# A change to a kernel

A Trainium2 kernel in raw Bass. Each change is traced through the code before it is run; then its result is given, and at the end why.

## The inputs

From the reference program:

~~~python
D_MODEL = 1024
BATCH = 1
SEQ = 512
DEPTH = 1
DA_HEADS = 8
DA_DH = 64
DA_QK = DA_HEADS * 2 * DA_DH
DA_V = DA_HEADS * 2 * DA_DH
DA_QBLOCK = 128
ROPE_THETA = 10000.0
GDN_HEADS = 8
GDN_DK = 128
GDN_DV = 128
GDN_QK = GDN_HEADS * GDN_DK
GDN_VW = GDN_HEADS * GDN_DV
GDN_CONV_DIM = 2 * GDN_QK + GDN_VW
CONV_K = 5
GDN_CHUNK = 64
N_EXPERTS = 16
EXPERT_FF = 2048
CAP_FACTOR = 2
NORM_EPS = 1e-6
IN_WIDTH = 2 * DA_QK + DA_V + GDN_CONV_DIM + GDN_VW + 4 * GDN_HEADS + 2 * D_MODEL
CHUNK = 64
BAND_PREV = 8
BAND = (BAND_PREV + 1) * CHUNK
REL_CLIP = 256
N_REL = REL_CLIP + CHUNK
W_A = D_MODEL // 2
HEAD_A = 64
H_A = W_A // HEAD_A
W_B = D_MODEL // 2
HEAD_B = 64
H_B = W_B // HEAD_B
DECAY_LORA = 64
A_LORA = 64
GATE_LORA = 128
D_FF = 4 * D_MODEL
ATT_COLS = 3 * W_A
RWKV_COLS = 3 * W_B + DECAY_LORA + A_LORA + GATE_LORA
GATE_COLS = 2 * D_MODEL
IN_COLS = ATT_COLS + RWKV_COLS + GATE_COLS
RMS_EPS = 1e-6
GN_EPS = HEAD_B * 1e-5
NEG_INF = -1e30
def setup_inputs(seed=0):
    out = dict(first_inputs(seed))
    for name, value in second_inputs(seed + 1).items():
        if name != "x":
            out[name + "_2"] = value
    return out
def setup_inputs(seed=0):
    import zlib
    import numpy as np
    out = dict(_drawn_inputs(seed))
    spreads = {}
    factors = {'gdn_norm_w': 3.597,
     'lambda_q1': 3.628,
     'lambda_k1': 8.0,
     'subln_w': 2.994,
     'norm2_w': 2.814,
     'lambda_k2': 2.856}
    for name, (base, spread) in spreads.items():
        noise = np.random.default_rng([zlib.crc32(name.encode()), seed]).standard_normal(out[name].shape)
        drawn = base * np.exp(spread * noise) if base else spread * noise
        out[name] = __import__('jax').numpy.asarray(drawn.astype(out[name].dtype))
    for name, factor in factors.items():
        out[name] = (out[name] * factor).astype(out[name].dtype)
    return out
~~~

## The kernel

This version passes the check below. Parts that the changes do not touch are left out, as marked.

~~~python
import math
from contextlib import ExitStack
import numpy as np
import concourse.bass as bass
from concourse import mybir
F32 = mybir.dt.float32
F32R = mybir.dt.float32r
ALU = mybir.AluOpType
ACT = mybir.ActivationFunctionType
AX = mybir.AxisListType
P = 128
T = 512
TC = T // P
D = 1024
DC = D // P
EPS = 1e-6
AH = 8
# ... lines 18 to 42 left out
for _name, _w in (("ident", P), ("ones", P), ("upto", P), ("from", P), ("cos", T), ("sin", T),
# ... lines 44 to 48 left out
def shape_constants():
# ... lines 50 to 54 left out
    put("ident", np.eye(P))
# ... lines 56 to 94 left out
CHAINS = (
# ... lines 96 to 113 left out
    "qk_proj 16, iv_c32_0 16, ro_logits 1, iv_c32_3 8, up_proj 32",
    "qk_rot 16, ab_turned 1, ro_turned 2, dn_proj 23",
    "v_proj 16, iv_c16_0 2, mo_gathered 18, eg2_proj 6",
    "ab_proj 2, b_qk 8, iv_c32_2 8, up_hi 32",
    "ab_cum 1, iv_rows0 16, mo_hturned 32, b_v 8, iv_c16_2 1, up_lo 32",
# ... lines 119 to 124 stand in the diff
    "gn_turned 16, iv_mm2 12",
    "gd_gram 16, r_proj 14",
    "ot_high 2, r_low 8",
    "sc_y0 8, s_rhs 4",
    "sc_y1 8, s_sa 4",
# ... lines 130 to 143 left out
    "qk_raw 16, ab_rows 1, ro_exp 1, m2_tanh 16",
# ... lines 145 to 149 left out
    "at_exp 64, iv_c32_1 16, mo_tanh 32, eg2_done 6, pn1_ln 2",
    "at_pt 32, iv_c16_1 2, mo_y 32, pn1_r 1",
    "an_sq 8, iv_rows1 16, mo_selt 16, pn1_sq 4",
# ... lines 153 to 180 left out
    "ab_t 2, iv_zero1 4, r_halves 7",
    "ab_abs 1, iv_pt1 8, r_prev 14",
    "ab_sp 2, iv_sel 2, r_shift 14",
    "ab_g 1, gd_neg 4, r_sig 9",
    "ab_gcc 2, gd_qdec 8, t_cum 4",
# ... lines 186 to 197 stand in the diff
    "gc_tap 96, mo_start 4",
    "gc_silu 24, mo_pair 15",
    "gn_ss 16, mo_sel 56",
    "gn_q 2, t_norm 4",
# ... lines 202 to 238 left out
M_X = (M_SMALL + 1846) // 8 * 8
# ... lines 240 to 244 left out
M_DYN = M_HI + 2 * SLOT
# ... lines 246 to 248 left out
def build_program(nc, a):
    ctx = ExitStack()
    with ctx:
        sbuf_at = (nc.sbuf_base + 127) // 128 * 128
        S = nc.alloc_sbuf_tensor_at("S", [P, M_END], F32, offset=sbuf_at)
        PS = ctx.enter_context(nc.psum_tensor("PS", [P, 8, 512], F32))
        sems = {}
        def sem(name):
            first = CHAIN_OF.get(name, (name, 0))[0]
            if first not in sems:
                sems[first] = ctx.enter_context(nc.semaphore(first))
            return sems[first]
        def count(name, value):
            return sem(name), value + CHAIN_OF.get(name, (name, 0))[1]
        def at(off, *shape):
            n = 1
            for s in shape:
                n *= s
            v = S[:, off:off + n]
            if len(shape) == 2:
                v = v.rearrange("p (a b) -> p a b", a=shape[0])
            elif len(shape) == 3:
                v = v.rearrange("p (a b c) -> p a b c", a=shape[0], b=shape[1])
            return v
# ... lines 273 to 290 left out
        def spread(col, n):
            return col.unsqueeze(2).to_broadcast([P, col.shape[1], n])
        def every(m, k):
            return m.unsqueeze(1).to_broadcast([P, k, m.shape[1]])
        def grid(v, k):
            return v.rearrange("p (a b) -> p a b", a=k)
        ident, ones = const("ident"), const("ones")
        X = at(M_X, TC, D)
# ... lines 299 to 322 left out
        GC = small(2, TC, 8)
# ... lines 324 to 330 left out
        GCT = diag[:, 0, :]
# ... lines 332 to 407 left out
        def norm_act(act, tag, ready, weight, first=None):
            act.activation(warm, eps, ACT.Ln).then_inc(sem(tag + "_ln"), 1)
            for tc in range(TC):
# ... lines 411 to 415 left out
                act.activation(HT[:, 2 * tc:2 * tc + 2, :], grid(X[:, tc, :], 2), ACT.Square,
                               accum_out=ss[:, tc:tc + 1]).then_inc(sem(tag + "_sq"), 1)
            act.wait_ge(*count(tag + "_sq", TC))
            act.activation(lnv, ss, ACT.Ln, bias=eps, scale=1.0 / D).then_inc(sem(tag + "_ln"), 1)
            act.wait_ge(*count(tag + "_ln", 2))
            act.activation(rs, lnv, ACT.Exp, scale=-0.5).then_inc(sem(tag + "_r"), 1)
# ... lines 422 to 425 left out
        def first_features_act(act):
# ... lines 427 to 431 left out
            for tc in range(TC):
                act.wait_ge(*count(f"x_in{tc}", 16))
                act.activation(SQ1[:, tc, :], X[:, tc, :], ACT.Square, accum_out=ss[:, tc:tc + 1]).then_inc(sem("n1_sq"), 1)
            act.wait_ge(*count("n1_sq", TC))
            act.activation(lnv, ss, ACT.Ln, bias=eps, scale=1.0 / D).then_inc(sem("n1_ln"), 1)
            act.wait_ge(*count("n1_ln", 2))
            act.activation(rs, lnv, ACT.Exp, scale=-0.5).then_inc(sem("n1_r"), 1)
        def first_features_pe(pe):
            pe.wait_ge(*count("ident_in", 16))
            for tc in range(TC):
                pe.wait_ge(*count(f"x_in{tc}", 16))
                for dc in range(DC):
                    mm = pe.transpose(PS[:, dc, block_of(tc)], X[:, tc, dc * P:(dc + 1) * P], ident)
# ... lines 445 to 462 left out
        def norm_dve(dve, tag):
            dve.wait_ge(*count(tag + "_r", 1))
            for tc in range(TC):
                dve.tensor_scalar(diag[:, tc, :], ident, rs[:, tc:tc + 1], None, ALU.mult)\
# ... lines 467 to 472 left out
        def paired(tc, dc):
            o = 256 * (dc // 2) + dc % 2
            return X[:, tc, o:256 * (dc // 2 + 1):2]
        def norm_pe(pe, tag):
            pe.wait_ge(*count(tag + "_dg", TC))
            for dc in range(DC):
                for tc in range(TC):
                    mm = pe.matmul(PS[:, norm_bank(tag, dc), tc * P:(tc + 1) * P], X[:, tc, dc * P:(dc + 1) * P],
                                   diag[:, tc, :], start=True, stop=True)
                mm.then_inc(sem(tag + "_tp"), 1)
        def keep_busy(pe, bank, n, width=256):
            for _ in range(n):
                pe.matmul(PS[:, bank, 0:width], ident, const("mask4")[:, 0:width], start=True, stop=True)
        def keep_warm(pe, bank, n):
            for _ in range(n):
                pe.matmul(PS[:, bank, 256:512], ident, const("mask4")[:, 0:256], start=True, stop=True)
# ... lines 489 to 531 left out
        OA = at(M_DYN + 12288, TC, D)
        A0 = M_DYN + 20480
        qk_raw = [at(A0 + o, T) for o in (0, 512, 2048, 2560)]
        qk_turned = at(A0 + 3072, 2, T)
        qk_tmp = at(A0 + 1024, 2, T)
# ... lines 537 to 543 stand in the diff
        coef = at(A0 + 6288, 32)
# ... lines 545 to 551 stand in the diff
        OT = QT
        QK = [QT[:, h, :] for h in range(8)] + [KT[:, h, :] for h in range(8)]
        A_STEPS = AH * TC
        A_SCALE = 64 ** -0.5
        def attention_pe(pe):
# ... lines 557 to 588 left out
            pe.wait_ge(*count("v_done", 8))
            pe.wait_ge(*count("ab_g", 1))
            pe.wait_ge(*count("ab_copied", 1))
            pe.matmul(PS[:, 4, 0:64], const("upto"), Gd.rearrange("p a b -> p (a b)"), start=True, stop=True)
            pe.matmul(PS[:, 4, 64:128], const("from"), Gd.rearrange("p a b -> p (a b)"), start=True, stop=True)
# ... lines 594 to 605 stand in the diff
                                   start=True, stop=True)
# ... lines 607 to 627 stand in the diff
                if s < A_STEPS:
# ... lines 629 to 635 stand in the diff
                if s >= 3:
                    values(s - 3)
            pe.wait_ge(*count("at_exp", 2 * A_STEPS))
        def heads_out_pe(pe):
            for h in range(AH):
# ... lines 641 to 643 left out
                for tc in range(TC):
                    mm = pe.transpose(PS[:, 4 + h % 2, tc * P:(tc + 1) * P], OA[:, tc, h * P:(h + 1) * P], ident)
                mm.then_inc(sem("an_turned"), 1)
        def attention_pool(pool):
            for kind, n in (("qk", 8), ("v", 4)):
# ... lines 649 to 654 stand in the diff
            act.wait_ge(*count("lam_sum", 1))
            act.activation(lam_e, lam_e, ACT.Exp).then_inc(sem("lam_exp"), 1)
            act.wait_ge(*count("ab_abs", 1))
            act.activation(nexp_a, row("a_log"), ACT.Exp).then_inc(sem("ab_exp"), 1)
            act.activation(tmp16b, tmp16, ACT.Exp, scale=-1.0).then_inc(sem("ab_exp"), 1)
            act.wait_ge(*count("ab_exp", 2))
            act.activation(tmp16b, tmp16b, ACT.Ln, bias=1.0).then_inc(sem("ab_ln"), 1)
            act.activation(BETA, ab[:, :, 16:32], ACT.Tanh, scale=0.5).then_inc(sem("ab_ln"), 1)
        def attention_act(act):
            for p in range(16):
                if p % 2 == 0 and p:
                    split_act(act, after(("qk", p // 2)) or ("v", 0))
# ... lines 667 to 678 stand in the diff
            for j in range(4):
                half, kh = divmod(j, 2)
                split_act(act, after(("v", j)) if j < 3 else ("g", 0, 0))
                if j == 2:
                    act.wait_ge(*count("ab_proj", 1))
# ... lines 684 to 692 left out
            act.activation(NEG_EG, GC, ACT.Exp).then_inc(sem("ab_decays"), 1)
            act.activation(GL, GLAST, ACT.Exp).then_inc(sem("ab_decays"), 1)
            act.wait_ge(*count("ab_kd", 2))
            act.activation(KD, KD, ACT.Exp).then_inc(sem("ab_decays"), 1)
            def exps(i):
                act.wait_ge(*count("at_negmax", i + 1))
# ... lines 699 to 732 stand in the diff
            split_act(act, ("g", 0, 1))
            act.wait_ge(*count("prepared", 4))
            for h in range(AH):
                act.wait_ge(*count("an_turned", h + 1))
# ... lines 737 to 740 left out
        def lambda_dve(dve):
# ... lines 742 to 750 left out
            dve.tensor_reduce(lam_e, lam_p, AX.X, ALU.add).then_inc(sem("lam_sum"), 1)
        def attention_dve(dve):
# ... lines 753 to 758 left out
            for p in range(16):
                dve.wait_ge(*count("qk_raw", p + 1))
                dve.tensor_tensor(QK[p], qk_raw[p % 4], const("cos"), ALU.mult).then_inc(sem("qk_cos"), 1)
# ... lines 762 to 788 left out
            dve.tensor_copy(GC[:, 0, :, :], cum[:, 0, :, 0:8]).then_inc(sem("ab_gcc"), 1)
            dve.tensor_copy(GC[:, 1, :, :], cum[:, 1, :, 8:16]).then_inc(sem("ab_gcc"), 1)
# ... lines 791 to 793 left out
            for d in range(2):
                dve.tensor_tensor(KD[:, d, :, :], GLAST[:, :, 8 * d:8 * d + 8], GC[:, d, :, :], ALU.subtract)\
                    .then_inc(sem("ab_kd"), 1)
            dve.wait_ge(*count("ab_decays", 1))
            dve.tensor_scalar(NEG_EG, NEG_EG, -1.0, None, ALU.mult).then_inc(sem("ab_done"), 1)
# ... lines 799 to 810 stand in the diff
                dve.wait_ge(*count("at_rcp", i + 1))
                dve.scalar_tensor_tensor(coef[:, i:i + 1], sums[:, i, 0:1], nlam, rcp[:, i, 1:2],
                                         ALU.mult, ALU.mult).then_inc(sem("at_coef"), 1)
                dve.wait_ge(*count("at_coef", i + 1))
                if i >= 2:
# ... lines 816 to 834 stand in the diff
                dve.tensor_tensor(o, o, spread(ors[:, :, h], P), ALU.mult).then_inc(sem("an_scaled"), 1)
        RAW = at(M_DYN, 12, T)
        TOK = at(M_DYN + 6144, 12, T)
        XTD = [at(M_DYN + 12288 + 2048 * d, HG, T) for d in range(2)]
# ... lines 839 to 854 left out
        def block_of(c):
            return slice(c * P, (c + 1) * P)
# ... lines 857 to 873 left out
        def write_select(pool, t):
            return pool.tensor_copy(select_rows(t).rearrange("p r (b j) -> p r b j", b=8),
                                    ident.rearrange("p (b r) -> p r b", r=HALF).unsqueeze(3)
                                    .to_broadcast([P, HALF, 8, HALF]))
# ... lines 878 to 1024 left out
        def inv_step_dve(dve, w, n, i):
# ... lines 1026 to 1033 left out
            dve.tensor_tensor(tmp, rows[:, :, s], w["W"][:, :, r:r + 1].to_broadcast([P, 16, m]), ALU.mult)\
# ... lines 1035 to 1037 left out
        def inv_wide_dve(dve, w, n):
            l = w["l"]
            dve.wait_ge(*count(f"iv_step{l}", 31 * (n + 1)))
            for i in range(2):
                dve.tensor_tensor(w["XT32"][:, :, HALF * i:HALF * i + HALF], w["W"],
                                  const("par")[:, i:i + 1].unsqueeze(2).to_broadcast([P, 16, HALF]), ALU.mult)\
# ... lines 1044 to 1078 left out
        def inv_lt_pool(pool, w, n):
            mask = const("lev_f" if w["forward"] else "lev_b")
            pool.tensor_tensor(units(w["LT"]), units(w["PT"]), mask.unsqueeze(1).unsqueeze(1).to_broadcast([P, HG, TC, P]), ALU.mult)\
# ... lines 1082 to 1088 left out
        def group_pe(pe, gr):
            def to_tokens(gi):
# ... lines 1091 to 1093 left out
                for c in range(TC):
                    mm = pe.transpose(PS[:, 2 + gi % 2, block_of(c)], RAW[:, gi % 12, block_of(c)], ident)
# ... lines 1096 to 1117 left out
        def turn_back_pe(pe, gr, places):
            for i in places:
                pe.wait_ge(*count("gn_scaled", 8 * gr + i + 1))
                if i == 0:
                    pe.wait_ge(*count("an_ot", AH))
# ... lines 1123 to 1125 left out
                for c in range(TC):
                    mm = pe.transpose(PS[:, 4 + i % 2, block_of(c)], TOK[:, BACK[i], block_of(c)], ident)
# ... lines 1128 to 1133 left out
        def group_act(act, gr):
# ... lines 1135 to 1142 left out
            for j in range(12):
# ... lines 1144 to 1158 left out
                if j == 11:
                    act.wait_ge(*count("gn_ss", 8 * (gr + 1)))
                    act.activation(rnorm_l, rnorm, ACT.Ln, bias=eps).then_inc(sem("gn_ln"), 1)
                    act.wait_ge(*count("gn_ln", gr + 1))
                    act.activation(rnorm, rnorm_l, ACT.Exp, scale=-0.5).then_inc(sem("gn_r"), 1)
# ... lines 1164 to 1166 left out
                for d, hl in {6: ((0, 0),), 7: ((0, 1), (0, 2)), 8: ((0, 3),), 9: ((1, 0), (1, 1)), 10: ((1, 2), (1, 3))}.get(j, ()):
                    act.wait_ge(*count("gd_neg", 2 * gr + d + 1))
                    for c in range(TC):
                        e = DE[d][:, hl, block_of(c)]
                        mm = act.activation(e, e, ACT.Exp, bias=NGC[:, d, c, HG * gr + hl:HG * gr + hl + 1])
# ... lines 1172 to 1180 left out
        def group_dve(dve, gr):
            def sum_squares(j):
                n = 8 * gr + j
                dve.wait_ge(*count("gn_sq", n + 1))
                dve.tensor_reduce(rnorm[:, j, :], grid(SQ[:, j % 2, :], TC), AX.X, ALU.add).then_inc(sem("gn_ss"), 1)
# ... lines 1186 to 1190 left out
            for j in range(12):
                gi = 12 * gr + j
                tile = 8 * (j // 4) + HG * gr + j % 4
                if j == 11:
                    sum_squares(7)
# ... lines 1196 to 1206 left out
                if 4 <= j < 11:
                    sum_squares(j - 4)
# ... lines 1209 to 1224 left out
        def beta_of(d, h):
            return BETA[:, :, 8 * d + h:8 * d + h + 1].to_broadcast([P, TC, P])
# ... lines 1227 to 1248 left out
        def heads_pe(pe, gr):
# ... lines 1250 to 1255 left out
            for i in range(2):
                pe.wait_ge(*count("gc_silu", 12 * gr + 11 + i))
                for c in range(TC):
                    mm = pe.transpose(PS[:, 6 + i, block_of(c)], RAW[:, 10 + i, block_of(c)], ident)
# ... lines 1260 to 1286 left out
        def heads_act(act, gr):
# ... lines 1288 to 1296 left out
            for d in range(2):
                act.wait_ge(*count(f"gd_erows{d}", 16 * (gr + 1)))
                act.activation(decayed(d), decayed(d), ACT.Exp).then_inc(sem("gd_eg"), 1)
# ... lines 1300 to 1451 left out
                        dve.tensor_copy(q["S"], PS[:, 4 * d + 3, :]).then_inc(sem(f"sc_state{d}"), 1)
                        continue
                    dve.tensor_tensor(grid(q["S"], HG), grid(q["S"], HG), beta_col(GL, d, c, gr), ALU.mult)\
                        .then_inc(sem(f"sc_faded{d}"), 1)
                    dve.wait_ge(*count(f"sc_faded{d}", 2 * gr + s))
                    dve.tensor_tensor(q["S"], q["S"], PS[:, 4 * d + 3, :], ALU.add).then_inc(sem(f"sc_state{d}"), 1)
# ... lines 1458 to 1473 left out
        def head_norms_act(act, gr):
# ... lines 1475 to 1477 left out
            for hl in range(HG):
                act.activation(ZN[gr][:, hl, :], OG[:, HG * gr + hl, :], ACT.Square).then_inc(sem("zn_sq"), 1)
            split_act(act, ("z", 1) if gr else ("g", 1, 1))
            for hl in range(HG):
                act.wait_ge(*count("zn_sum", HG * gr + hl + 1))
                act.activation(ZN[gr][:, hl, :], PS[:, 2 + hl, :], ACT.Ln, bias=eps, scale=1.0 / P).then_inc(sem("zn_ln"), 1)
            for hl in range(HG):
                act.wait_ge(*count("zn_ln", (HG + 1) * gr + 1 + hl + 1))
                act.activation(ZN[gr][:, hl, :], ZN[gr][:, hl, :], ACT.Exp, scale=-0.5).then_inc(sem("zn_r"), 1)
# ... lines 1487 to 1540 left out
        OTL = at(M_DYN, AH, T)
        OTH = [at(M_DYN + (14336 if h < 4 else 10240) + T * h, T) for h in range(AH)]
# ... lines 1543 to 1573 left out
        def merge_pe(pe):
# ... lines 1575 to 1595 left out
            def turn(half, tc):
# ... lines 1597 to 1604 left out
                for dc in range(4):
                    mm = pe.transpose(PS[:, n % 2, block_of(dc)], paired(tc, 4 * half + dc), ident)
# ... lines 1607 to 1636 left out
        def merge_act(act):
# ... lines 1638 to 1658 left out
            for tc in range(TC):
# ... lines 1660 to 1662 left out
                act.activation(SQ2, X[:, tc, :], ACT.Square, accum_out=ss[:, tc:tc + 1]).then_inc(sem("n2_sq"), 1)
            act.wait_ge(*count("n2_sq", TC))
            act.activation(lnv, ss, ACT.Ln, bias=eps, scale=1.0 / D).then_inc(sem("n2_ln"), 1)
            act.wait_ge(*count("n2_ln", 2))
            act.activation(rs, lnv, ACT.Exp, scale=-0.5).then_inc(sem("n2_r"), 1)
        def merge_dve(dve):
# ... lines 1669 to 1699 left out
            for half in range(2):
                for tc in range(TC):
                    dve.wait_ge(*count("out_proj", 8 * half + 4 + tc + 1))
                    xs = X[:, tc, 512 * half:512 * half + 512]
# ... lines 1704 to 1851 left out
        def moe_loads(eng):
# ... lines 1853 to 1861 left out
            eng.dma_start(NORMF, a["rows"][0].unsqueeze(0).to_broadcast([P, D])).then_inc(sem("router_in"), 16)
# ... lines 1863 to 1871 left out
        def router_pe(pe):
            pe.wait_ge(*count("ro_aff", 1))
            for tc in range(TC):
                mm = pe.transpose(PS[0:NE, 3, tc * P:(tc + 1) * P], AFF[:, tc, :], ident)
# ... lines 1876 to 1878 left out
            for tc in range(TC):
                mm = pe.transpose(PS[:, 3, tc * NE:(tc + 1) * NE], CUM[0:NE, tc * P:(tc + 1) * P], ident[0:NE, 0:NE])
            mm.then_inc(sem("ro_turned"), 1)
        def router_act(act):
            act.wait_ge(*count("ro_shift", 1))
            act.activation(AFF, LOG, ACT.Exp).then_inc(sem("ro_exp"), 1)
        def router_dve(dve):
# ... lines 1886 to 1889 left out
            dve.tensor_reduce(rmax, LOG, AX.X, ALU.max).then_inc(sem("ro_max"), 1)
# ... lines 1891 to 1893 left out
            dve.tensor_reduce(rsum, AFF, AX.X, ALU.add).then_inc(sem("ro_sum"), 1)
# ... lines 1895 to 1897 left out
            dve.tensor_tensor(AFF, AFF, spread(rrec, NE), ALU.mult).then_inc(sem("ro_aff"), 1)
# ... lines 1899 to 1915 left out
            dve.tensor_copy(POS.rearrange("p e t -> p t e"), grid(PS[:, 3, 0:TC * NE], TC)).then_inc(sem("ro_pos"), 1)
            dve.wait_ge(*count("ro_pos", 1))
# ... lines 1918 to 1930 left out
        def experts_pe(pe):
# ... lines 1932 to 1962 left out
            def turn_down(i, e):
                for g in range(2):
# ... lines 1965 to 1967 left out
                    for t in range(4):
                        mm = pe.transpose(PS[:, n % 2, t * P:(t + 1) * P], HTOK2[n % 2][:, t:T:4], ident)
# ... lines 1970 to 1992 left out
            def last_scatter():
# ... lines 1994 to 2004 left out
                for dc in (6, 7):
                    for tc in range(TC):
                        mm = pe.transpose(PS[:, dc, block_of(tc)], X[:, tc, block_of(dc)], ident)
                    mm.then_inc(sem("n3_tp"), 1)
            def first_turns(tc):
                pe.wait_ge(*count("mo_acc", 8 * (PAIRS - 1) + 2 * (tc + 1)))
                for dc in range(6):
                    mm = pe.transpose(PS[:, dc, block_of(tc)], X[:, tc, block_of(dc)], ident)
                    if tc == TC - 1:
                        mm.then_inc(sem("n3_tp"), 1)
            def body(i):
# ... lines 2016 to 2022 left out
                for b, sel in enumerate((SELW, SELW2)):
                    for tc in range(TC):
                        mm = pe.transpose(PS[:, b, tc * P:(tc + 1) * P], sel[:, tc, :], ident)
# ... lines 2026 to 2039 left out
            pe.wait_ge(*count("ro_pos", 1))
# ... lines 2041 to 2080 left out
        def experts_dve(dve):
# ... lines 2082 to 2104 left out
            def body(i):
# ... lines 2106 to 2117 left out
                for e in range(2):
# ... lines 2119 to 2133 left out
                    if e == 0 and is_first(i):
                        dve.wait_ge(*count("mo_used", FIRST))
                        for tc in range(TC):
                            dve.tensor_copy(ACCX[:, tc, :], X[:, tc, :]).then_inc(sem("mo_start"), 1)
                        dve.wait_ge(*count("mo_start", TC))
            select(0, None, None)
            dve.tensor_scalar(AFH.rearrange("p e t -> p t e"), AFF, 0.5, None, ALU.mult).then_inc(sem("ro_pos"), 1)
            dve.wait_ge(*count("ro_pos", 2))
# ... lines 2142 to 2144 left out
            for m in range(8):
                dve.wait_ge(*count("mo_scattered", 8 * (PAIRS - 1) + m + 1))
                s = slice(512 * (m % 2), 512 * (m % 2) + 512)
                dve.tensor_tensor(X[:, m // 2, s], ACCX[:, m // 2, s], PS[:, 6 + m % 2, :], ALU.add).then_inc(sem("mo_acc"), 1)
        SQF = at(E0 + 4096, D)
        XW = [at(o, D) for o in (E0 + 5120, E0 + 7168, M_DYN, M_DYN + 1024)]
        def weighted_rows_pool(pool, tc):
# ... lines 2152 to 2156 left out
            pool.tensor_tensor(XW[tc], X[:, tc, :], NORMF, ALU.mult).then_inc(sem("n3_w"), 1)
        def final1_act(act):
            def squares(tc):
                act.wait_ge(*count("mo_acc", 8 * (PAIRS - 1) + 2 * (tc + 1)))
                if tc:
                    act.wait_ge(*count("f1_sq", tc))
                act.activation(SQF, X[:, tc, :], ACT.Square, accum_out=ss[:, tc:tc + 1]).then_inc(sem("f1_sq"), 1)
            def weighted_squares(tc):
                act.wait_ge(*count("n3_w", tc + 1))
                act.activation(XW[tc], XW[tc], ACT.Square, accum_out=ss3[:, tc:tc + 1]).then_inc(sem("n3_sq"), 1)
            act.activation(warm, eps, ACT.Ln).then_inc(sem("f1_ln"), 1)
            squares(0)
            split2_act(act, ("qk", 0))
            squares(1)
# ... lines 2171 to 2175 left out
            for tc in (2, 3):
                squares(tc)
                weighted_squares(tc)
            act.wait_ge(*count("f1_sq", TC))
            act.activation(lnv, ss, ACT.Ln, bias=eps, scale=1.0 / D).then_inc(sem("f1_ln"), 1)
            act.wait_ge(*count("n3_v", 1))
            act.activation(lnv3, lnv3, ACT.Ln, bias=eps2, scale=1.0 / D).then_inc(sem("n3_ln"), 1)
            act.wait_ge(*count("n3_ln", 1))
            act.activation(rs, lnv3, ACT.Exp, scale=-0.5).then_inc(sem("n3_r"), 1)
            act.wait_ge(*count("f1_ln", 2))
            act.activation(rs1, lnv, ACT.Exp, scale=-0.5).then_inc(sem("f1_r"), 1)
# ... lines 2187 to 2193 left out
        def block1_rows_dve(dve):
            dve.wait_ge(*count("f1_r", 1))
            for tc in range(TC):
                dve.scalar_tensor_tensor(X[:, tc, :], X[:, tc, :], rs1[:, tc:tc + 1], NORMF, ALU.mult, ALU.mult)\
# ... lines 2198 to 2216 left out
        full, part, rows2 = (DC, 256), (4, 256), (2, D)
# ... lines 2218 to 2222 left out
        MERGE2_SRC = ((a["proj_a_2"], 0, part), (a["proj_b_2"], 0, part),
# ... lines 2224 to 2299 left out
        def bias_dve(dve):
# ... lines 2301 to 2303 left out
            dve.tensor_copy(e[:, 0:255], r[:, 0:1].to_broadcast([H2, 255])).then_inc(sem("ext_set"), 1)
            dve.tensor_copy(e[:, 575:TOE], r[:, N_REL - 1:N_REL].to_broadcast([H2, TOE - 575])).then_inc(sem("ext_set"), 1)
# ... lines 2306 to 2330 left out
        def band_pe(pe):
# ... lines 2332 to 2355 left out
            def turn(u):
# ... lines 2357 to 2360 left out
                for d in range(2):
                    for kc in range(tc + 1):
                        mm = pe.transpose(PS[:, 4 + d, block_of(kc)], SB[:, u % 4, d, block_of(kc)], ident)
                mm.then_inc(sem("b_turned"), 1)
            def values(u):
# ... lines 2366 to 2369 left out
                for d in range(2):
                    h = 2 * m + d
                    for kc in range(tc + 1):
                        mm = pe.matmul(PS[64 * d:64 * d + 64, 6, block_of(tc)], V2[:, kc, 64 * h:64 * h + 64],
                                       PT2[:, u % 2, d, block_of(kc)], start=(kc == 0), stop=(kc == tc))
# ... lines 2375 to 2404 left out
        def band_act(act):
# ... lines 2406 to 2414 left out
            def exps(u):
                act.wait_ge(*count("b_negmax", u + 1))
                for d in range(2):
                    w = SB[:, u % 4, d, 0:P * (BAND[u][1] + 1)]
                    act.activation(w, w, ACT.Exp, bias=nm2[:, 2 * u + d:2 * u + d + 1],
                                   accum_out=sm2[:, 2 * u + d:2 * u + d + 1]).then_inc(sem("b_exp"), 1)
# ... lines 2421 to 2426 left out
            def output(m):
                act.wait_ge(*count("b_pv", TC * (m + 1)))
                act.activation(YAT[:, m, :], PS[:, 6, :], ACT.Copy).then_inc(sem("b_yat"), 1)
            act.wait_ge(*count("x2_kept", 16))
            for s in range(UNITS2 + 4):
                if s >= 8 and s % TC == 0:
                    output(s // TC - 2)
# ... lines 2434 to 2445 left out
            output(3)
        def band_dve(dve):
# ... lines 2448 to 2457 left out
            for u, (m, tc) in enumerate(BAND):
# ... lines 2459 to 2463 left out
                dve.scalar_tensor_tensor(SB[:, u % 4, :, 0:n], PS[:, b:b + 2, 0:n], A_SCALE, TB[:, 2 * m:2 * m + 2, o:o + n],
                                         ALU.mult, ALU.add).then_inc(sem("b_biased"), 1)
                dve.wait_ge(*count("b_biased", u + 1))
                dve.tensor_reduce(nm2[:, 2 * u:2 * u + 2], SB[:, u % 4, :, 0:n], AX.X, ALU.max, negate=True)\
# ... lines 2468 to 2499 left out
        def turn_pe(pe, n, src):
            if n >= 2:
                pe.wait_ge(*count("t_tok", n - 1 if n < 4 else n))
            for tc in range(TC):
                mm = pe.transpose(PS[:, turned_bank(n), block_of(tc)], src[:, block_of(tc)], ident)
# ... lines 2505 to 2556 left out
        def shift_act(act):
            def gates(m):
                for w, (dst, bias) in enumerate(((LW, s_w0h), (AG, s_a0h))):
                    act.wait_ge(*count("r_low", 2 * m + w + 1))
                    act.activation(dst[:, m, :], PS[:, 4 + 2 * w + m % 2, :], ACT.Tanh, bias=bias[:, m:m + 1], scale=0.5)\
                        .then_inc(sem("r_gates"), 1)
            def key_squares(m):
# ... lines 2564 to 2567 left out
                act.activation(KSQ[m], FR[:, 4 + m, :], ACT.Square, scale=vec("k_k", m)).then_inc(sem("t_sq"), 1)
            def exps(m):
                act.wait_ge(*count("t_cs", 2 * (m + 1)))
                act.activation(KH[:, m, :], CS[m], ACT.Exp, scale=-1.0).then_inc(sem("t_exps"), 1)
                act.activation(LW[:, m, :], LW[:, m, :], ACT.Exp).then_inc(sem("t_exps"), 1)
            for i in range(14):
# ... lines 2574 to 2595 left out
                if i == 8:
# ... lines 2597 to 2599 left out
                    for m in range(4):
                        act.wait_ge(*count("t_ln", m + 1))
                        act.activation(PS[:, 4 + m, :], PS[:, 4 + m, :], ACT.Exp, scale=-0.5, bias=s_c30).then_inc(sem("t_rn"), 1)
                    for m in range(4):
                        act.activation(AR[m][:, :, 1, :], grid(CS[m], TC), ACT.Exp).then_inc(sem("t_exps"), 1)
                if i == 9:
                    act.wait_ge(*count("t_ends", 12))
                    act.activation(e_mid, cmid, ACT.Exp).then_inc(sem("t_ends_exp"), 1)
                    act.activation(e_end, cend, ACT.Exp).then_inc(sem("t_ends_exp"), 1)
                    act.activation(e_rest, e_rest, ACT.Exp).then_inc(sem("t_ends_exp"), 1)
# ... lines 2610 to 2855 left out
        def state_pe(pe):
            heads = [(h, h // 2, h % 2) for h in range(H2)]
            def values(c, bank, part, first, last):
                for h, m, d in heads:
                    mm = pe.matmul(PS[:, bank + d, 64 * m:64 * m + 64], SCO[:, part, h, block_of(c)],
                                   VT[:, c, 64 * h:64 * h + 64], start=(first and h < 2), stop=(last and h >= 6))
                return mm
            def states(c, bank, part, first):
                for h, m, d in heads:
                    s = slice(64 * d, 64 * d + 64)
                    mm = pe.matmul(PS[:, bank + d, 64 * m:64 * m + 64], AR[m][s, c, part, :],
# ... lines 2867 to 2917 left out
        def state_dve(dve):
            def col(t, c):
                return spread(t[:, :, c], 64)
            def bonus_values(half):
# ... lines 2922 to 2924 left out
                dve.tensor_tensor(o, v, bon[:, :, h].unsqueeze(3).to_broadcast([P, TC, 4, 64]), ALU.mult)\
# ... lines 2926 to 2931 left out
            def spreads(c):
# ... lines 2933 to 2935 left out
                dve.tensor_reduce(gm[:, g], y, AX.X, ALU.add).then_inc(sem("g_step"), 1)
# ... lines 2937 to 2941 left out
                dve.tensor_reduce(gv[:, g], SQS, AX.X, ALU.add).then_inc(sem("g_var"), 1)
# ... lines 2943 to 2988 left out
        def rout_act(act):
            act.activation(warm, eps, ACT.Ln).then_inc(sem("g_ln"), 1)
            act.wait_ge(*count("g_var", TC))
            act.activation(gl_, gv, ACT.Ln, bias=s_gneps, scale=1.0 / 64).then_inc(sem("g_ln"), 1)
            act.wait_ge(*count("g_ln", 2))
            act.activation(gv, gl_, ACT.Exp, scale=-0.5).then_inc(sem("g_ln"), 1)
# ... lines 2995 to 3073 left out
        def merge2_act(act):
# ... lines 3075 to 3077 left out
            for k in range(4):
                for m in (2, 3):
                    for name in ahead.get((k, m), ()):
                        split2_act(act, name)
                    for j in range(2):
                        g, gate = 8 * (m - 2) + 2 * k + j, MG_T[:, 2 * (m - 2) + j, :]
                        act.wait_ge(*count("m2_scaled", 4 * k + 2 * (m - 2) + j + 1))
                        act.activation(gate, gate, ACT.Tanh, scale=0.5, bias=s_gbh[:, g:g + 1]).then_inc(sem("m2_tanh"), 1)
# ... lines 3086 to 3136 left out
        def post_square_act(act, tag, U, tc):
            if tc:
                act.wait_ge(*count(tag + "_sq", tc))
            act.activation(SQJ, rows_of(U, tc), ACT.Square, accum_out=ss[:, tc:tc + 1]).then_inc(sem(tag + "_sq"), 1)
        def post_norm_act(act, tag):
            act.wait_ge(*count(tag + "_sq", TC))
            act.activation(lnv, ss, ACT.Ln, bias=eps, scale=1.0 / D).then_inc(sem(tag + "_ln"), 1)
            act.wait_ge(*count(tag + "_ln", 2))
            act.activation(rs, lnv, ACT.Exp, scale=-0.5).then_inc(sem(tag + "_r"), 1)
# ... lines 3146 to 3213 left out
        def ffn_act(act):
# ... lines 3215 to 3221 left out
            act.activation(lnv, ss, ACT.Ln, bias=eps, scale=1.0 / D).then_inc(sem("n4_ln"), 1)
            act.wait_ge(*count("n4_ln", 2))
            act.activation(rs, lnv, ACT.Exp, scale=-0.5).then_inc(sem("n4_r"), 1)
# ... lines 3225 to 3237 left out
            for tc in range(TC):
# ... lines 3239 to 3244 left out
                act.activation(lnv[:, c], ss[:, c], ACT.Ln, bias=eps, scale=1.0 / D).then_inc(sem("pn2_ln"), 1)
                act.wait_ge(*count("pn2_ln", 2 * tc - 2))
                act.activation(rs[:, c], lnv[:, c], ACT.Exp, scale=-0.5).then_inc(sem("pn2_r"), 1)
# ... lines 3248 to 3327 left out
        def block2_sp(sp):
            sp.wait_ge(*count("mo_used", 24 * PAIRS))
            for n, (src, shape, done, value) in enumerate(loads2):
# ... lines 3331 to 3365 left out
                if n == where2[("o", 3)]:
                    sp.wait_ge(*count("m2_proj", 26))
                    sp.dma_start(S[:, M_X:M_X + TC * D], x2_dram).then_inc(sem("x2_back"), 16)
                    sp.dma_start(ROWM, a["rows"][1].unsqueeze(0).to_broadcast([P, D])).then_inc(sem("x2_back"), 16)
                if n == where2[("d", 0)]:
                    sp.wait_ge(*count("pn1_x", TC))
                    sp.dma_start(ROWF, a["rows"][2].unsqueeze(0).to_broadcast([P, D])).then_inc(sem("rowf_in"), 16)
# ... lines 3373 to 3376 left out
            for tc in range(TC):
                sp.wait_ge(*count("pn2_x", tc + 1))
                sp.dma_start(out_v[:, tc, :], X[:, tc, :]).then_inc(sem("stored"), 16)
# ... lines 3380 to 3382 left out
        def _(sp):
            first = list(where)
            sp.dma_start(slot_of(first[0]), loads[0][0]).then_inc(sem("w_loaded0"), 16)
            sp.dma_start(ident, a["shape_constants"][:, 0:P]).then_inc(sem("ident_in"), 16)
            x_v = a["x"][0].rearrange("(tc p) d -> p tc d", p=P)
            for tc in range(TC):
                sp.dma_start(X[:, tc, :], x_v[:, tc, :]).then_inc(sem(f"x_in{tc}"), 16)
# ... lines 3390 to 3393 left out
            sp.dma_start(row("lam"), lv.unsqueeze(0).to_broadcast([P, 256])).then_inc(sem("small_in"), 16)
            sp.dma_start(S[:, M_ROWS:M_ROWS + 32], a["dt_a"].unsqueeze(0).to_broadcast([P, 32])).then_inc(sem("small_in"), 16)
# ... lines 3396 to 3398 left out
            for n, (src, done, value) in enumerate(loads):
# ... lines 3400 to 3404 left out
                if n == where[("g", 0, 2)]:
                    sp.wait_ge(*count("ext_set", 3))
                    sp.dma_start(toe_dram.rearrange("h (p x) -> h p x", p=P)[:, :, 0:TOE],
                                 EXT[0:H2, :].unsqueeze(1).to_broadcast([H2, P, TOE])).then_inc(sem("ext_out"), 16)
                    sp.wait_ge(*count("ab_rows", 1))
                    for d in range(2):
                        rows = gct_dram[32 * d:32 * d + 32, :].rearrange("(h c) t -> c h t", c=TC)
                        sp.dma_start(rows, GCT[32 * d:32 * d + 32, :]).then_inc(sem("gct_out"), 16)
# ... lines 3413 to 3440 left out
                if n == where[("o", 1)]:
                    sp.wait_ge(*count("mg_proj", 32))
                    sp.dma_start(X, a["x"][0].rearrange("(tc p) d -> p tc d", p=P)).then_inc(sem("x_back"), 16)
# ... lines 3444 to 3519 left out
~~~

## The check

Each version is built for the chip and then run in the instruction-level simulator with its race detector on. The run must end, and the outputs must be finite and agree with the reference within bounds. A version can fail by a data race, a semaphore race, a deadlock, NaN or inf, wrong values, a read of memory that it has not written, or a refusal by the build. The simulator fills memory that was never written with NaN and refuses most reads of bytes that still belong to an earlier tile. The race detector takes semaphore waits and drains, with what follows from them, as order. Queue order serves between TensorE's matmuls and transposes, except in the row-tile case below; on another engine it does not order a compute instruction's write after an earlier compute instruction's read, whatever the distance. It also counts as data races, when nothing orders them, two engines on one PSUM bank and 32-partition quadrant, reads included; two matmuls from different row tiles of one tiling mode into one bank and quadrant; and two Pool instructions in which different Q7 cores both read or both write the same 16 partitions, the cores being counted from each operand's start partition. A wait on an engine's compute instruction covers its earlier compute instructions. Most reads of SBUF or PSUM bytes last written under another tensor's name are refused, padding included.

## Change 1, to the kernel above

~~~diff
--- before.py
+++ after.py
@@ -119,6 +119,7 @@
     "at_scores 32, iv_step0 62, mo_used 192, iv_step3 31",
     "at_turned 32, iv_wide0 8, mo_turned 8",
     "at_pv 32, iv_mm0 24, mo_scattered 64, iv_mm3 12",
+    "an_ss 8",
     "an_turned 8, iv_low0 10, b_scores 16, iv_rows2 8",
     "gp_proj 24, b_turned 16, iv_step2 31",
     "gt_turned 24, b_pv 16, iv_wide2 4",
@@ -186,12 +187,12 @@
     "ab_gc 1, gd_rows0 32, t_kk 4",
     "ab_kd 2, gd_erows0 32, t_kp 8",
     "ab_done 2, t_ends 12",
-    "at_max 32, gd_rows1 32, ro_aff 1",
+    "gd_rows1 32, ro_aff 1",
     "at_negmax 32, gd_erows1 32, ro_round 9",
     "at_rcp 32, ro_top 8, iv_asm3 10",
     "at_coef 32, ro_mask 3, iv_diag3 6",
     "at_pd 32, ro_slot 1, iv_rows3 8",
-    "at_o 8, ro_pos 2, iv_low3 5",
+    "at_o 32, ro_pos 2, iv_low3 5",
     "ot_low 2, t_cs 8",
     "an_scaled 8, t_bonus 4",
     "pads 1, t_max 4",
@@ -537,7 +538,6 @@
         pr = at(A0 + 2048, 2, 2, T)
         pd = at(A0 + 4096, 2, T)
         pT = at(A0 + 5120, 2, T)
-        mx = at(A0 + 6144, 4, 2)
         nmx = at(A0 + 6152, 4, 2)
         sums = at(A0 + 6160, 32, 2)
         rcp = at(A0 + 6224, 32, 2)
@@ -545,7 +545,7 @@
         oss = at(A0 + 6320, TC, 8)
         oln = at(A0 + 6352, TC, 8)
         ors = at(A0 + 6384, TC, 8)
-        osq = at(A0 + 6416, TC, P)
+        osq = [at(o, TC, P) for o in (A0 + 6416, A0)]
         WAB2 = at(A0 + 5120, DC, 64)
         WABH, WABL = WAB2[:, :, 0:32], WAB2[:, :, 32:64]
         ABR = at(A0 + 5632, T)
@@ -594,12 +594,12 @@
             pe.matmul(PS[:, 4, 128:192], ones, Gd.rearrange("p a b -> p (a b)"), start=True, stop=True)\
                 .then_inc(sem("ab_cum"), 1)
             def scores(i):
-                h, qc, b = i // TC, i % TC, 2 * (i % 2)
+                h, qc, b = i // TC, i % TC, 2 * (i % 3)
                 if i == 0:
                     pe.wait_ge(*count("qk_done", 16))
                     pe.wait_ge(*count("qk_sin", 16))
-                if i >= 2:
-                    pe.wait_ge(*count("at_exp", 2 * (i - 1)))
+                if i >= 3:
+                    pe.wait_ge(*count("at_exp", 2 * (i - 2)))
                 for t in range(2):
                     s = slice(64 * t, 64 * t + 64)
                     mm = pe.matmul(PS[:, b + t, :], QT[s, h, qc * P:(qc + 1) * P], KT[s, h, :],
@@ -607,21 +607,20 @@
                 mm.then_inc(sem("at_scores"), 1)
             def turn(i):
                 pe.wait_ge(*count("at_pd", i + 1))
-                if i < 2:
-                    pe.wait_ge(*count("ab_done", 2))
-                    pe.wait_ge(*count("ab_rows", 1))
-                else:
-                    pe.wait_ge(*count("at_pt", i - 1))
+                if i:
+                    pe.wait_ge(*count("at_pt", i))
                 for kc in range(TC):
-                    mm = pe.transpose(PS[:, 4 + i % 2, kc * P:(kc + 1) * P], pd[:, i % 2, kc * P:(kc + 1) * P], ident)
+                    mm = pe.transpose(PS[:, 6, kc * P:(kc + 1) * P], pd[:, i % 2, kc * P:(kc + 1) * P], ident)
                 mm.then_inc(sem("at_turned"), 1)
             def values(i):
                 h, qc = i // TC, i % TC
                 pe.wait_ge(*count("at_pt", i + 1))
-                if qc == 0 and h >= 2:
-                    pe.wait_ge(*count("at_o", h - 1))
+                if i == 0:
+                    pe.wait_ge(*count("ab_rows", 1))
+                if i >= TC:
+                    pe.wait_ge(*count("at_o", i - TC + 1))
                 for kc in range(TC):
-                    mm = pe.matmul(PS[:, 6 + h % 2, qc * P:(qc + 1) * P], pT[:, i % 2, kc * P:(kc + 1) * P],
+                    mm = pe.matmul(PS[:, 7, qc * P:(qc + 1) * P], pT[:, i % 2, kc * P:(kc + 1) * P],
                                    V[:, kc, h * P:(h + 1) * P], start=(kc == 0), stop=(kc == TC - 1))
                 mm.then_inc(sem("at_pv"), 1)
             for s in range(A_STEPS + 3):
@@ -629,7 +628,7 @@
                     scores(s)
                 if s == 1:
                     pe.wait_ge(*count("ab_gc", 1))
-                    pe.transpose(PS[0:64, 4, 192:320], GC.rearrange("p d c h -> p (d c h)"), ident)\
+                    pe.transpose(PS[0:64, 7, 0:P], GC.rearrange("p d c h -> p (d c h)"), ident)\
                         .then_inc(sem("ab_turned"), 1)
                 if 2 <= s <= A_STEPS + 1:
                     turn(s - 2)
@@ -649,6 +648,12 @@
                 for j in range(n):
                     split_pool(pool, (kind, j))
             split_pool(pool, ("g", 0, 0))
+            for h in range(AH):
+                pool.wait_ge(*count("at_o", TC * (h + 1)))
+                if h >= 2:
+                    pool.wait_ge(*count("an_ss", h - 1))
+                o = OA[:, :, h * P:(h + 1) * P]
+                pool.tensor_tensor(osq[h % 2], o, o, ALU.mult).then_inc(sem("an_sq"), 1)
             pool.wait_ge(*count("an_scaled", AH))
             split_pool(pool, ("g", 0, 1))
         def rates_act(act):
@@ -667,12 +672,13 @@
                 act.wait_ge(*count("qk_proj", p + 1))
                 if p >= 4:
                     act.wait_ge(*count("qk_cos", p - 3))
-                act.activation(qk_raw[p % 4], PS[:, p % 4, :], ACT.Copy).then_inc(sem("qk_raw"), 1)
+                part = A_SCALE if p < 8 else 1.0
+                act.activation(qk_raw[p % 4], PS[:, p % 4, :], ACT.Copy, scale=part).then_inc(sem("qk_raw"), 1)
                 if p >= 2:
                     act.wait_ge(*count("qk_sin", p - 1))
                 for k in range(4):
                     mm = act.activation(qk_turned[quadrant(k), p % 2, :], PS[quadrant(k ^ 1), p % 4, :], ACT.Copy,
-                                        scale=1.0 if k % 2 else -1.0)
+                                        scale=part if k % 2 else -part)
                 mm.then_inc(sem("qk_rot"), 1)
             act.wait_ge(*count("wab_in", 16))
             act.activation(r32(WABH), wab, ACT.Copy).then_inc(sem("wab_high"), 1)
@@ -699,34 +705,24 @@
                 if i >= 2:
                     act.wait_ge(*count("at_pd", i - 1))
                 for t in range(2):
-                    act.activation(pr[:, i % 2, t, :], PS[:, 2 * (i % 2) + t, :], ACT.Exp,
-                                   bias=nmx[:, i % 4, t:t + 1], scale=A_SCALE,
+                    act.activation(pr[:, i % 2, t, :], PS[:, 2 * (i % 3) + t, :], ACT.Exp,
+                                   bias=nmx[:, i % 4, t:t + 1],
                                    accum_out=sums[:, i, t:t + 1]).then_inc(sem("at_exp"), 1)
             def copy_turned(i):
                 act.wait_ge(*count("at_turned", i + 1))
                 if i >= 2:
                     act.wait_ge(*count("at_pv", i - 1))
-                act.activation(pT[:, i % 2, :], PS[:, 4 + i % 2, :], ACT.Copy).then_inc(sem("at_pt"), 1)
-            def squares(h):
-                act.wait_ge(*count("at_o", h + 1))
-                if h:
-                    act.wait_ge(*count("an_sq", h))
-                for tc in range(TC):
-                    mm = act.activation(osq[:, tc, :], OA[:, tc, h * P:(h + 1) * P], ACT.Square, accum_out=oss[:, tc, h:h + 1])
-                mm.then_inc(sem("an_sq"), 1)
+                act.activation(pT[:, i % 2, :], PS[:, 6, :], ACT.Copy).then_inc(sem("at_pt"), 1)
             for s in range(A_STEPS + 2):
                 if s < A_STEPS:
                     exps(s)
                 if s == 1:
                     act.wait_ge(*count("ab_turned", 1))
-                    act.activation(GCT[0:64, :], PS[0:64, 4, 192:320], ACT.Copy).then_inc(sem("ab_rows"), 1)
+                    act.activation(GCT[0:64, :], PS[0:64, 7, 0:P], ACT.Copy).then_inc(sem("ab_rows"), 1)
                 if s >= 2:
                     copy_turned(s - 2)
-                if s >= 9 and (s - 9) % TC == 0:
-                    squares((s - 9) // TC)
             act.activation(warm, eps, ACT.Ln).then_inc(sem("an_ln"), 1)
-            squares(AH - 1)
-            act.wait_ge(*count("an_sq", AH))
+            act.wait_ge(*count("an_ss", AH))
             act.activation(oln, oss, ACT.Ln, bias=eps, scale=1.0 / P).then_inc(sem("an_ln"), 1)
             act.wait_ge(*count("an_ln", 2))
             act.activation(ors, oln, ACT.Exp, scale=-0.5).then_inc(sem("an_r"), 1)
@@ -799,12 +795,9 @@
             dve.tensor_scalar(NGC, GC, -1.0, None, ALU.mult).then_inc(sem("ab_done"), 1)
             dve.wait_ge(*count("lam_diff", 2))
             def maxima(i):
-                b = 2 * (i % 2)
+                b = 2 * (i % 3)
                 dve.wait_ge(*count("at_scores", i + 1))
-                dve.tensor_reduce(mx[:, i % 4, :], PS[:, b:b + 2, :], AX.X, ALU.max).then_inc(sem("at_max"), 1)
-                dve.wait_ge(*count("at_max", i + 1))
-                dve.tensor_scalar(nmx[:, i % 4, :], mx[:, i % 4, :], -A_SCALE, None, ALU.mult)\
-                    .then_inc(sem("at_negmax"), 1)
+                dve.tensor_reduce(nmx[:, i % 4, :], PS[:, b:b + 2, :], AX.X, ALU.max, negate=True).then_inc(sem("at_negmax"), 1)
             def mix(i):
                 dve.wait_ge(*count("at_exp", 2 * (i + 1)))
                 dve.reciprocal(rcp[:, i, :], sums[:, i, :]).then_inc(sem("at_rcp"), 1)
@@ -816,19 +809,26 @@
                     dve.wait_ge(*count("at_turned", i - 1))
                 dve.scalar_tensor_tensor(pd[:, i % 2, :], pr[:, i % 2, 1, :], coef[:, i:i + 1], pr[:, i % 2, 0, :],
                                          ALU.mult, ALU.add).then_inc(sem("at_pd"), 1)
-            def output(h):
-                dve.wait_ge(*count("at_pv", TC * (h + 1)))
-                dve.tensor_tensor(OA[:, :, h * P:(h + 1) * P], grid(PS[:, 6 + h % 2, :], TC),
-                                  rcp[:, TC * h:TC * h + TC, 0:1].to_broadcast([P, TC, P]), ALU.mult)\
+            def output(i):
+                h, qc = i // TC, i % TC
+                dve.wait_ge(*count("at_pv", i + 1))
+                dve.tensor_scalar(OA[:, qc, h * P:(h + 1) * P], PS[:, 7, block_of(qc)], rcp[:, i, 0:1], None, ALU.mult)\
                     .then_inc(sem("at_o"), 1)
+            def sum_squares(h):
+                dve.wait_ge(*count("an_sq", h + 1))
+                dve.tensor_reduce(oss[:, :, h], osq[h % 2], AX.X, ALU.add).then_inc(sem("an_ss"), 1)
             for s in range(A_STEPS + 2):
                 if s >= 2:
                     mix(s - 2)
                 if s < A_STEPS:
                     maxima(s)
-                if s >= 8 and (s - 8) % TC == 0:
-                    output((s - 8) // TC)
-            output(AH - 1)
+                if s >= 4:
+                    output(s - 4)
+                if s >= 9 and (s - 9) % TC == 0:
+                    sum_squares((s - 9) // TC)
+            output(A_STEPS - 2)
+            output(A_STEPS - 1)
+            sum_squares(AH - 1)
             dve.wait_ge(*count("an_r", 1))
             for h in range(AH):
                 o = OA[:, :, h * P:(h + 1) * P]
~~~

### Trace

1. The hunks, in order.
 - CHAINS: a new chain "an_ss 8"; `at_max` dropped from its chain; `at_o` goes from 8 to 32.
 - Buffers: `mx` removed; `osq` becomes two [TC, P] buffers, at A0+6416 and at A0.
 - PE scores: banks 2*(i%3), so 0 to 5, with the `at_exp` wait moved to i >= 3.
 - PE turn: bank 6 only, waiting `at_pt` i; the waits on `ab_done` 2 and `ab_rows` 1 leave it.
 - PE values: bank 7 only, waiting `ab_rows` at i == 0 and `at_o` i-3 from i = 4.
 - The GC transpose moves to PS[0:64, 7, 0:128].
 - Pool: squares of OA per head into `osq[h % 2]`.
 - ACT: q copies scaled by `A_SCALE`, exps without scale, reads of banks 2*(i%3), 6 and 7, squares removed.
 - DVE: negated max written straight to `nmx`, `output(i)` per query chunk from bank 7, `sum_squares(h)` into `oss`.

2. Chain counts. `at_o` is incremented once per `output(i)`. The loop s = 4..31 (inside A_STEPS+2 = 34 trips, s up to 33) gives i = 0..29, and the two tail calls give 30 and 31: 32 increments, matching "at_o 32". `an_ss` gets h = 0..6 at s = 9, 13, ..., 33 and h = 7 at the end, which is 8. `an_sq` gets 8 from Pool. The counts agree.

3. Scaling. Is q scaled consistently? `part` = 0.125 for p < 8, and QK[0..7] are QT. The raw copy and the turned copy both carry `part`, so both rope terms are scaled. The score is then already multiplied by 64^-0.5, `nmx` is the negated max of it, and exp takes bias `nmx` with no scale. The values match the old ones, and 0.125 is a power of two.

4. Score banks. scores(3) writes banks 0 and 1 after `at_exp` 2, which is exps(0). scores(31) uses banks 2 and 3 and waits `at_exp` 58, which is exps(28), also i%3 == 1. maxima(i-3) precedes exps(i-3) through `at_negmax`. `nmx[i % 4]`: maxima(4) waits `at_scores` 5, behind which stands `at_exp` 4, so exps(0) has read slot 0. This closes.

5. Bank 4 early. scores(2) now writes banks 4 and 5, while `cum` was placed in bank 4. Is it still being read? PE waits `ab_gc` 1 at s = 1, before scores(2). The two GC copies come before the left-out lines 791 to 793, which should hold the `ab_gc` increment, and a wait on an engine's compute instruction covers its earlier compute instructions. Where GLAST is read from stands in left-out lines, so nothing is concluded against it. Earlier users of banks 4 to 7 stand behind the `v_done` 8 and `ab_copied` 1 waits as far as printed.

6. Bank 6. turn(i) waits `at_pt` i, so copy_turned(i-1) has finished reading. copy_turned(i) waits `at_turned` i+1. Between turn(i) and turn(i+1) the single bank is handed over both ways. `pd[i % 2]`: mix(i) waits `at_turned` i-1. `pT[i % 2]`: copy(i) waits `at_pv` i-1. All ordered.

7. Bank 7 and the GC rows. PE transposes into bank 7, ACT reads it into GCT with `ab_rows`, and values(0) waits `ab_rows` 1 before its first matmul. Closed by that line.

8. Bank 7 in the loop. Can DVE read bank 7 while PE writes it? DVE `output(i)` waits `at_pv` i+1 and reads `PS[:, 7, block_of(qc)]`. PE values(i+1) waits `at_pt` i+2 and, for i+1 >= 4, `at_o` (i+1)-3, which is output(i-3). First trip: output(0) is at DVE step 4, after mix(2) and maxima(4). values(1) is at PE step 4, after scores(4), turn(2) and the `at_pt` 2 wait. values(1) has no `at_o` wait.

9. Does an indirect path order that pair? turn(2), ahead of values(1) on PE, waits `at_pd` 3, which is mix(2); mix(2) is ahead of output(0) on DVE, so it does not cover output(0). `at_pt` 2 is copy_turned(1) on ACT, behind `at_turned` 2, likewise earlier. In the other direction, output(0) waits `at_pv` 1 only, and maxima(4) waits scores(4), which PE issues before values(1). Nothing orders output(0) against values(1). turn(3) waits `at_pd` 4, mix(3), which follows output(0), so values(2) is ordered after output(0); values(1) is not.

10. Middle trip: output(10) waits `at_pv` 11 at DVE step 14. values(11) on PE step 14 waits `at_pt` 12 and `at_o` 8, which is output(7). Once more unordered. Tail: output(30) waits `at_pv` 31, and values(31) waits `at_pt` 32 and `at_o` 28. The same gap. The columns differ (0:128 against 128:256), but both span all 128 partitions of one 2 KiB bank. The Trainium skill's PSUM page states that a TensorE write and a VectorE read in one bank and quadrant collide even at disjoint columns. The old code alternated `6 + h % 2` and read a head's bank only after its four chunks, so the next head wrote the other bank.

11. Pool and norm parts. Pool's product for h waits `at_o` 4(h+1), and `osq[h % 2]` reuse waits `an_ss` h-1. DVE `sum_squares(0)` at s = 9 waits `an_sq` 1, needing output(3) from s = 7: no cycle. The last, `sum_squares(7)`, needs output(31), issued just before. osq[1] at A0..A0+511 overlays `qk_raw[0]`, last read by the rope product and finished long before; `pr` begins at A0+2048. ACT waits `an_ss` 8 before reading `oss`. All operands are SBUF, legal for Pool. For values(i), `at_o` i-3 comes from DVE step i, earlier than PE step i+3, so no deadlock appears.

12. Weighing: arithmetic, counts and progress hold. The one fault is bank 7 shared by PE values(i+1) and DVE output(i) with no semaphore between them, present in nearly every trip and missing from the order itself rather than from a schedule. The forecast is that the race detector reports a PSUM bank conflict.

Verdict before the run: it fails with a data race (chance of passing: 4 in 100).

### Result

The version failed with a data race.

~~~text
PsumBankConflict: PSUM bank conflict (core 0): PE WRITE(PS) and the earlier DVE READ(PS) both use PSUM bank 7, partitions 0-31, and nothing orders them: the earlier instruction is DVE instruction #106 and engine PE is only synchronized with DVE instructions through #104.
Prior Instruction I-13044 : DVE TensorScalarPtr wait:S[at_pv]>=1 out=[dt.float32@S_49_set+34328:[[52760, 128], [1, 128]]] in=[dt.float32@PS_set+3584:[[4096, 128], [1, 128]], dt.float32@S_49_set+48744:[[52760, 128], [1, 1]]] op0=AluOpType.mult reverse0=False op1=AluOpType.bypass reverse1=False apply_transpose=False is_tensor_scalar_addr=False is_scalar_tensor_tensor=False is_tensor_tensor_scan=False negate_second_output=False  update:S[at_o]++1
Current Instruction I-1283 :  PE Matmult wait:S[at_pt]>=2 out=[dt.float32@PS_set+3712:[[4096, 128], [1, 128]]] in=[dt.float32@S_49_set+30232:[[52760, 128], [1, 128]], dt.float32@S_49_set+48152:[[52760, 128], [1, 128]]] start_tensor_calc=True stop_tensor_calc=False tile_size=(128, 128) tile_position=(0, 0) 
~~~

## Trying a fix

Step 9 found it: DVE #106, which waits `at_pv` 1, is output(0); the PE matmul waiting `at_pt` 2 is values(1), bank 7. PE must wait for output(i-1) before values(i): `at_o` i from i = 1, keeping the single bank.

~~~diff
--- before.py
+++ after.py
@@ -618,6 +618,6 @@
                 if i == 0:
                     pe.wait_ge(*count("ab_rows", 1))
-                if i >= TC:
-                    pe.wait_ge(*count("at_o", i - TC + 1))
+                if i:
+                    pe.wait_ge(*count("at_o", i))
                 for kc in range(TC):
                     mm = pe.matmul(PS[:, 7, qc * P:(qc + 1) * P], pT[:, i % 2, kc * P:(kc + 1) * P],
~~~

values(i) now follows output(i-1), and output(i) already follows values(i) through `at_pv`, so bank 7 is handed over both ways. The risk is a deadlock. output(i-1) stands at DVE step i+3 and needs scores(i+3) and values(i-1), both issued by PE before values(i); values(31) needs output(30), which follows the loop. No cycle appears and no count changes. A later fault, hidden in left-out lines, remains possible. Chance of passing: 88 in 100.

The patched version passed the check.

The run confirms that `at_o` i orders `values(i)` after `output(i-1)`, with no deadlock and no further reported fault; it was not run on a chip. This cures the fault, since `at_pv` already orders the other direction. It gives up the overlap of one chunk's bank 7 matmuls with the DVE read of the chunk before. The three score bank pairs, single turning bank and Pool squares stay. No other bank needed mending.

## Why change 1 failed

The deciding rule, stated by the Trainium skill's PSUM page, is that two engines may not use one bank and quadrant unordered, even at disjoint columns. Before the change, the next head's writes went to the other bank, and `at_o` h-1 held a bank's reuse until its last read was done.

A chip would be harmed too whenever the accesses overlap: the page reports `PSUM_COLLISION`, status 1004 and mostly wrong data for colliding reads.

The trace in hindsight. Steps 8 and 9 decided it, and they hold.

One slip is in step 2, "The loop s = 4..31". `output(s - 4)` runs for s = 4 to 33, giving i = 0 to 29, and the two tail calls bring the count to 32. The step's total stands.

Step 5 rests on left-out lines for the `ab_gc` increment and the readers of bank 4. The patched version keeps those lines unchanged and passed, which settles that doubt for the simulator only. No second fault was named.

To carry over. When a change narrows a PSUM read from a whole group to one chunk while matmuls keep filling the same bank, check that each next write to the same quadrants is ordered after the immediately preceding read, by its own wait or through other waits. Between two engines, disjoint columns of one bank and quadrant give no protection.
